# A change to a kernel

A Trainium2 kernel in Tile. Each change is traced through the code before it is run; then its result is given, and at the end why.

## The inputs

From the reference program:

~~~python
D_MODEL = 1024
BATCH = 1
SEQ = 256
DEPTH = 1
DEC_BATCH = 8
DEC_SEQ = 8
PAST_LEN = 1024
PAGE_SIZE = 128
N_HEADS = 16
HEAD_DIM = 64
KV_HEADS = 2
GROUP = N_HEADS // KV_HEADS
CMP_BLOCK = 32
CMP_STRIDE = 16
CMP_HIDDEN = 2 * HEAD_DIM
SEL_BLOCK = 64
N_SELECT = 16
N_LOCAL = 2
WINDOW = 512
Q_BLOCK = 128
KV_SLOTS = 4
D_INNER = D_MODEL
SSM_HEAD_DIM = 64
SSM_HEADS = D_INNER // SSM_HEAD_DIM
SSM_GROUPS = 4
HEADS_PER_GROUP = SSM_HEADS // SSM_GROUPS
D_STATE = 128
CONV_W = 4
CONV_DIM = D_INNER + 2 * SSM_GROUPS * D_STATE
SSD_CHUNK = 128
N_EXPERT_GROUPS = 4
EXPERTS_PER_GROUP = 8
N_EXPERTS = N_EXPERT_GROUPS * EXPERTS_PER_GROUP
TOP_K_IN_GROUP = 2
D_EXPERT = 512
EPS = 1e-6
IN_SPLITS = (N_HEADS * HEAD_DIM, 6 * KV_HEADS * HEAD_DIM, 3 * N_HEADS, D_INNER, CONV_DIM, SSM_HEADS, 2 * D_MODEL)
D_IN_PROJ = N_HEADS * HEAD_DIM + 6 * KV_HEADS * HEAD_DIM + 3 * N_HEADS + D_INNER + CONV_DIM + SSM_HEADS + 2 * D_MODEL
kernel_name = 'hybrid_nsa_mamba2_hmoe_step'
~~~

The reference program's inputs, by name, type and shape:

~~~text
x_prompt: float32 [1, 256, 1024]
x_sample: float32 [8, 8, 1024]
cache_kv: float32 [1, 80, 128, 4, 2, 64]
cache_win_kv: float32 [1, 8, 512, 2, 2, 64]
state_conv: float32 [1, 8, 3, 2048]
state_ssm: float32 [1, 8, 16, 64, 128]
page_table: int32 [8, 8]
norm1: float32 [1, 1024]
w_in: float32 [1, 1024, 6976]
q_norm: float32 [1, 64]
k_norm: float32 [1, 3, 64]
cmp_pe: float32 [1, 2, 32, 64]
cmp_w1: float32 [1, 2, 2048, 128]
cmp_w2: float32 [1, 2, 128, 64]
conv_w: float32 [1, 4, 2048]
conv_b: float32 [1, 2048]
dt_bias: float32 [1, 16]
a_log: float32 [1, 16]
d_skip: float32 [1, 16]
ssm_norm: float32 [1, 1024]
w_branch_attn: float32 [1, 1024, 1024]
w_branch_ssm: float32 [1, 1024, 1024]
w_out: float32 [1, 1024, 1024]
norm2: float32 [1, 1024]
w_router_group: float32 [1, 1024, 4]
b_router_group: float32 [1, 4]
w_router_expert: float32 [1, 1024, 32]
b_router_expert: float32 [1, 32]
w_exp_gate: float32 [1, 32, 1024, 512]
w_exp_up: float32 [1, 32, 1024, 512]
w_exp_down: float32 [1, 32, 512, 1024]
~~~

## The kernel

This version passes the check below. Parts that the changes do not touch are left out, as marked.

~~~python
import math
import numpy as np
from contextlib import ExitStack, nullcontext
import concourse.bass as bass
import concourse.tile as tile
from concourse import mybir
from concourse._compat import with_exitstack
F32 = mybir.dt.float32
F32R = mybir.dt.float32r
BF16 = mybir.dt.bfloat16
I32 = mybir.dt.int32
U32 = mybir.dt.uint32
AF = mybir.ActivationFunctionType
OP = mybir.AluOpType
AX = mybir.AxisListType
PSUM = bass.MemoryType.PSUM
NEG = -1.0e30
EPS = 1e-6
WARM = (10, 4, 20, 4, 4)
SSD_ORDER = (1, 0, 0, 1, 0, 1, 0)
ATT_ORDER = (0, 1, 0, 1, 1, 0)
RING_AHEAD = (1, 2, 1, 1, 3, 5, 0)
RATES = (6, 3, 1.1, 1)
RING_SLOTS = (8, 5, 2, 2, 1)
T = 320
NP = 256
SLOTS = 64
BIGROW = 100000.0
def _slopes():
    return np.exp2(-8.0 * np.arange(1, 17, dtype=np.float32) / 16).astype(np.float32)
def _consts():
    i = np.arange(128)
    j = np.arange(64)
    blk = j // 8
    t = j % 8
    parts = {}
    def put(d, name, a):
        a = np.asarray(a, np.float32)
        full = np.zeros((128, a.shape[1]), np.float32)
        full[:a.shape[0]] = a
        d[name] = full
    A, B = {}, {}
    put(A, "ident", np.eye(128))
    put(A, "iota1", np.tile(np.arange(1, 65), (128, 1)))
    put(A, "iota0", np.tile(np.arange(32), (128, 1)))
    put(A, "g4321", np.tile(np.array([4, 3, 2, 1]), (128, 1)))
    put(A, "p64x4", (i % 64)[:, None] * 4)
    put(A, "U", i[:, None] <= i[None, :])
    put(A, "LS", i[:, None] > i[None, :])
    same = blk[:, None] == blk[None, :]
    put(A, "U8", same & (j[:, None] <= j[None, :]))
    put(A, "bsel", blk[:, None] == np.arange(8)[None, :])
    put(A, "bs4", (i % 32 // 8)[:, None] == np.arange(4)[None, :])
    put(A, "L8", same & (j[:, None] > j[None, :]))
    put(A, "bd64", np.kron(np.eye(2), np.ones((64, 64))) / 64.0)
    row = np.arange(128)
    rb, rt = row // 32, row % 32
    u8p = np.zeros((64, 2, 128))
    for h in range(2):
        for r in range(128):
            if rt[r] < 8:
                u8p[:, h, r] = (blk == h * 4 + rb[r]) & (t <= rt[r])
    put(A, "u8p", u8p.reshape(64, 256))
    put(A, "tsel", (t[:, None] == np.arange(8)[None, :]))
    s2 = _slopes().reshape(2, 8)
    put(A, "isl", 1.0 / s2[(i // 64)])
    put(A, "nsl", np.tile(np.repeat(-s2.T[:, :, None], 2, 2).reshape(1, 32), (128, 1)))
    put(A, "psl", np.tile(s2.T.reshape(1, 16), (128, 1)))
# ... lines 69 to 87 left out
    put(B, "jid", np.tile(np.arange(16), (128, 1)))
# ... lines 89 to 110 left out
    ca = np.concatenate(list(A.values()), 1)
    cb = np.concatenate(list(B.values()), 1)
    return ca, offs[0], cb, offs[1]
def _bcast(ap, n, off, pattern):
    return bass.AP(tensor=ap.tensor, offset=ap.offset + off, ap=[[0, n]] + pattern)
def _drive(main, fill=(), rate=1.0):
# ... lines 117 to 122 left out
    while any(alive[:len(main)]):
        order = sorted((k for k in range(len(streams)) if alive[k]), key=lambda k: vt[k])
        for k in order:
            if cond[k] is not None:
# ... lines 127 to 133 left out
            except StopIteration:
                alive[k] = False
                break
            if callable(c):
# ... lines 138 to 143 left out
class _Body:
    def __init__(s, ctx, tc, I, O, ca_off, cb_off, stop=None, dbg=None):
        s.ctx, s.tc, s.nc, s.I, s.O = ctx, tc, tc.nc, I, O
        s.ao, s.bo = ca_off, cb_off
        s.stop = stop
        s.dbg = dbg or {}
        s.flags = set()
        s.n = 0
    def pool(s, name, bufs=1, side="left", space=None):
        kw = dict(name=name, bufs=bufs, reuse_waits="tile")
        if space is not None:
            kw["space"] = space
        else:
            kw["side"] = side
        return s.tc.alloc_tile_pool(**kw)
    def dump(s, name, ap):
        if name in s.dbg:
            s.nc.sync.dma_start(s.dbg[name], ap)
    def ca(s, name, rows=128):
        o, n = s.ao[name]
        if o < s.na:
            return s.cA[:rows, o:o + n]
        return s.cA2[:rows, o - s.na:o - s.na + n]
    def cb(s, name, rows=128):
        o, n = s.bo[name]
        return s.cB[:rows, o:o + n]
    def ps_set(s, **bufs):
        if s.psx is not None:
            s.psx.release()
        s.pb = bufs
        s.psx = s.pool("psx", space=PSUM)
    def ps(s, tag, shape, dt=F32):
        s.n += 1
        if tag == "mm" and tag not in s.pb:
            return s.psm.tile(shape, dt, name=f"{tag}{s.n}", tag=tag, bufs=2)
        return s.psx.tile(shape, dt, name=f"{tag}{s.n}", tag=tag, bufs=s.pb[tag])
    def tl(s, pool, shape, dt, tag, bufs=1):
        s.n += 1
        return pool.tile(shape, dt, name=f"{tag}_{s.n}", tag=tag, bufs=bufs)
    def mm(s, out, lhsT, rhs, start, stop):
        return s.nc.tensor.matmul(out, lhsT, rhs, start=start, stop=stop, skip_group_check=True)
    def warm(s, n, after=None, tag="tp"):
        if n:
            i = s.ca("ident")
            p = s.ps(tag, [128, 128])
            with s.tc.issue_after(after.ins) if after is not None else nullcontext():
                for _ in range(n):
                    s.mm(p, i, i, True, True)
    def tr(s, out, in_, k=128):
        return s.nc.tensor.transpose(out, in_, s.ca("ident")[:k, :k])
    def setup(s):
# ... lines 195 to 208 left out
        s.pd = s.tc.alloc_tile_pool(name="pd", bufs=1, space=bass.MemoryType.DRAM)
# ... lines 210 to 227 left out
    def setup2(s):
# ... lines 229 to 264 left out
        s.sng = c[:, 80:88]
        s.pe = c[:, 88:120].rearrange("p (k f) -> p k f", k=2)
        s.n2 = s.tl(s.pc, [128, 8], F32, "n2")
        nc.gpsimd.tensor_copy(s.n2, c[:, 120:128])
# ... lines 269 to 282 left out
    def sgather(s, b):
        return s.gather(b, 1, s.pB, 1) if b % 3 == 2 else s.gather(b, 1, s.praw, 2)
    def gather(s, b, half, pool, bufs, tag="raw"):
        tab = s.I["cache_kv"].rearrange("l a t (h s) g d -> (l a t h) (s g d)", h=2)
        c = s.tl(pool, [128, 4, 2, 256], F32, tag, bufs=bufs)
        for t in range(4):
            for j in range(2):
                s.nc.gpsimd.indirect_dma_start(
                    out=c[:, t, j], out_offset=None, in_=tab,
                    in_offset=bass.IndirectOffsetOnAxis(ap=s.idx[:, j * 2 + half, b * 4 + t:b * 4 + t + 1], axis=0))
        return c
    def rms_small(s, ss, out, n, scale, keep=lambda a: a):
        nc = s.nc
        keep(nc.scalar.activation(out, ss, AF.Ln, bias=s.eps[:n], scale=scale))
        return keep(nc.scalar.activation(out, out, AF.Exp, scale=-0.5))
    def split(s, hi, lo, src, scale=None):
        nc = s.nc
        if scale is None:
            s.last_split = [nc.scalar.activation(hi, src, AF.Copy),
                            nc.vector.tensor_tensor(lo, src, hi.bitcast(F32), op=OP.subtract)]
        else:
            nc.scalar.activation(hi, src, AF.Copy, scale=scale)
            nc.vector.scalar_tensor_tensor(lo, src, scale, hi.bitcast(F32), op0=OP.mult, op1=OP.subtract)
# ... lines 306 to 311 left out
        def norm(i, n):
            scr = s.tl(s.pst, [128, 1024], F32, "xscr", bufs=3)
            keep(nc.scalar.activation(scr[:n], s.xt[:n, i], AF.Square, accum_out=ss[:n, i:i + 1]))
            s.rms_small(ss[:n, i:i + 1], ss[:n, 4 + i:5 + i], n, 1.0 / 1024, keep)
            keep(nc.vector.scalar_tensor_tensor(scr[:n], s.xt[:n, i], ss[:n, 4 + i:5 + i], s.n1[:n], op0=OP.mult, op1=OP.mult))
            return scr
        def cols(i, n, scr):
            for h in range(2):
                p = s.ps("tp", [128, 4, 128])
                for k in range(4):
                    kk = h * 4 + k
                    tr = s.tr(p[:, k, :n], scr[:n, kk * 128:(kk + 1) * 128], n)
                hi, lo = (x[:, 4 * h:4 * h + 4, i * 128:i * 128 + n] for x in (s.xh, s.xl))
                a = keep(nc.scalar.activation(hi, p[:, :, :n], AF.Copy))
                b = keep(nc.vector.tensor_tensor(lo, p[:, :, :n], hi.bitcast(F32), op=OP.subtract))
            return tr, a, b
# ... lines 328 to 336 left out
    def proj(s, groups, then=None):
        pool = s.pw
        wts = {}
        def load(g):
            if g < len(groups):
                w = s.tl(pool, [128, 8, 256], F32, "w", bufs=2)
                groups[g][0](w)
                wts[g] = w
        def split(q):
            g, view, m, post, x = q
            whl = s.tl(pool, [128, 2, 8, 128], F32R, "whl", bufs=2)
            hi, lo = whl[:, 0], whl[:, 1]
            src = view(wts[g])
            if len(src.shape) == 4:
                a = src.shape[2]
                s.split(hi.rearrange("p k (a c) -> p k a c", a=a), lo.rearrange("p k (a c) -> p k a c", a=a), src)
            else:
                s.split(hi[:, :, :m], lo[:, :, :m], src)
            return hi, lo
        tiles = [(g, v, m, p, x) for g, (l, ts, x) in enumerate(groups) for v, m, p in ts]
# ... lines 357 to 363 left out
        for i, (g, v, m, post, x) in enumerate(tiles):
# ... lines 365 to 375 left out
            for k in range(8):
                s.mm(p[:m], hi[:, k, :m], xh[:, k], k == 0, False)
                s.mm(p[:m], hi[:, k, :m], xl[:, k], False, False)
                s.mm(p[:m], lo[:, k, :m], xh[:, k], False, k == 7)
            post(p)
            yield 3300
    def wload(s, c0, n=256):
        def f(w):
            s.nc.sync.dma_start(w[:, :, :n], s.I["w_in"][0, :, c0:c0 + n].rearrange("(k p) c -> p k c", p=128))
        return f
    def rstd_wide(s, ms, out):
        nc = s.nc
        nc.scalar.activation(out, ms, AF.Ln, bias=s.eps, scale=1.0)
        s.last_rstd = nc.scalar.activation(out, out, AF.Exp, scale=-0.5)
    def norm_rr(s, dst, ps):
        nc = s.nc
        sq = s.tl(s.pst, [128, T], F32, "sq", bufs=2)
        nc.scalar.activation(sq, ps, AF.Square)
        nc.vector.tensor_copy(dst, ps)
        p2 = s.ps("tp", [128, T])
        s.mm(p2, s.ca("bd64"), sq, True, True)
        rr = s.tl(s.pst, [128, T], F32, "rr", bufs=2)
        s.rstd_wide(p2, rr)
        return rr
    def ph_a(s):
# ... lines 401 to 416 left out
        I, O = s.I, s.O
        def post_kv(j):
            def f(p):
# ... lines 420 to 429 left out
                else:
                    t = s.kvT[:, j]
                    nc.vector.tensor_copy(t, p)
                pt = s.ps("tp", [128, 3, 128])
                for i in range(3):
                    n = 128 if i < 2 else 64
                    s.tr(pt[:n, i], t[:, i * 128:i * 128 + n])
                nc.scalar.copy(kvtok[:, 0:2, j * 128:(j + 1) * 128], pt[:, 0:2])
                nc.scalar.copy(kvtok[:64, 2, j * 128:(j + 1) * 128], pt[:64, 2])
                if j in (3, 5):
                    nc.vector.tensor_copy(s.vp[:, :, j // 4], pt[:, 0:2])
                if j == 5:
                    p2 = s.ps("tp", [128, 128])
# ... lines 443 to 451 left out
            def f(p):
                t = s.tl(s.pst, [128, T], F32, "qt", bufs=2)
                rr = s.norm_rr(t, p)
                nc.vector.scalar_tensor_tensor(s.qT[:, r], t[:, 0:256], s.qgs[:, r:r + 1], rr[:, 0:256], op0=OP.mult, op1=OP.mult)
                if r == 4:
                    s.late = s.last_rstd.ins
                for g in range(2):
                    u = slice(g * 64, (g + 1) * 64)
                    nc.vector.scalar_tensor_tensor(s.qbd[u, :, g, r], t[u, 256:320].rearrange("p (b t) -> p b t", t=8),
                                                   s.qg[u], rr[u, 256:320].rearrange("p (b t) -> p b t", t=8),
                                                   op0=OP.mult, op1=OP.mult)
            return f
        groups = []
        for j in range(3):
            groups.append((s.wload(1024 + j * 256),
                           [(lambda w, u=u: w[:, :, u * 128:(u + 1) * 128], 128, post_kv(2 * j + u)) for u in range(2)], None))
        def load_ag(w):
            nc.sync.dma_start(w[:, :, 0:48], I["w_in"][0, :, 1792:1840].rearrange("(k p) c -> p k c", p=128))
            nc.sync.dma_start(w[:, :, 48:64], I["w_in"][0, :, 4912:4928].rearrange("(k p) c -> p k c", p=128))
        groups.append((load_ag, [(lambda w: w[:, :, 0:64], 64, s.post_ag)], None))
        for j in range(4):
            def load_q(w, j=j):
# ... lines 474 to 482 left out
                for g in range(2):
                    nc.sync.dma_start(
                        w[:, :, g * 128:(g + 1) * 128],
                        I["w_in"][0, :, g * 512 + j * 128:g * 512 + j * 128 + 128].rearrange("(k p) c -> p k c", p=128))
            groups.append((load_q, [(lambda w, u=u: w.rearrange("p k (g c) -> p k g c", g=2)[:, :, :, u * 64:(u + 1) * 64],
                                     128, post_q(2 * j + u)) for u in range(2)], None))
        yield from s.proj(groups)
    def post_ag(s, p):
        nc = s.nc
        ag = s.tl(s.pst, [64, T], F32, "agT")
        nc.vector.tensor_copy(ag, p[:64])
        pt = s.ps("tp", [128, 3, 64])
        for i in range(3):
            n = 128 if i < 2 else 64
            s.tr(pt[:n, i], ag[:, i * 128:i * 128 + n], 64)
        raw = s.tl(s.pst, [128, 3, 64], F32, "agraw")
        nc.vector.memset(raw[:, 2], 0.0)
        nc.vector.tensor_copy(raw[:, 0:2], pt[:, 0:2])
        nc.vector.tensor_copy(raw[:64, 2], pt[:64, 2])
        g = s.gtok
        nc.scalar.activation(g, raw[:, :, 0:48], AF.Exp, scale=-1.0)
# ... lines 504 to 531 left out
    def ph_cmp_setup(s):
        nc = s.nc
        P = s.pB = s.pool("pBc", side="right")
# ... lines 535 to 543 left out
        def w1_split(kv):
            for h in range(2):
                u = slice(h * 8, h * 8 + 8)
                s.split(s.w1h[:, kv, u], s.w1l[:, kv, u], w1[kv][:, u])
# ... lines 548 to 555 left out
    def chtile(s):
        s.chn += 1
        p, t = ((s.pB, "ch"), (s.pga, "ga"), (s.pah, "ah"))[s.chn % 3]
        return s.tl(p, [128, 2, 4, 300], F32R, t)
    def ph_b_setup(s):
        nc = s.nc
        P = s.pB = s.pool("pB", side="right")
# ... lines 563 to 570 left out
        R = [slice(g * 64, (g + 1) * 64) for g in range(2)]
# ... lines 572 to 577 left out
    def q2_parts(s, a, b):
        R = [slice(g * 64, (g + 1) * 64) for g in range(2)]
        for g in range(2):
            q = s.qT[R[g], a:b]
            hi = s.q2[R[g], g, a:b]
            s.nc.scalar.activation(hi, q, AF.Copy)
            s.nc.gpsimd.tensor_tensor(s.q2[R[1 - g], g, a:b], q, hi.bitcast(F32), op=OP.subtract)
    def gelu2(s, x, n):
        nc = s.nc
        t = s.tl(s.pB, [128, 292], F32, "gt", bufs=2)[:, :n]
        nc.scalar.activation(t, x, AF.Square)
        nc.vector.scalar_tensor_tensor(t, t, 1.0 / 0.044715, x, op0=OP.add, op1=OP.mult)
        nc.scalar.activation(t, t, AF.Tanh, scale=0.044715 * float(np.sqrt(2.0 / np.pi)))
        nc.vector.scalar_tensor_tensor(x, t, 1.0, x, op0=OP.add, op1=OP.mult)
    def cgather(s, b):
        return s.gather(b, 0, s.pah, 1, "al") if b % 3 == 2 else s.gather(b, 0, s.praw, 2)
    def st_cmp(s):
        nc = s.nc
        P = s.pB
# ... lines 597 to 600 left out
        for kv in range(2):
            for g in range(2):
                v = s.kvT[g * 64:(g + 1) * 64, kv, 0:256].rearrange("p (c e j) -> p j e c", e=8, j=2)
                nc.gpsimd.tensor_copy(pc[0:64, kv, :, g * 18:g * 18 + 16], v[:, 0])
                nc.gpsimd.tensor_copy(pc[64:128, kv, :, g * 18:g * 18 + 16], v[:, 1])
            nc.gpsimd.tensor_copy(pc[:, kv, :, 16], s.pe[:, kv, 0:8])
            nc.gpsimd.tensor_copy(pc[:, kv, :, 17], s.pe[:, kv, 8:16])
        for pr in range(4):
# ... lines 609 to 695 left out
    def recip_gate(s, out, sums, gate):
        nc = s.nc
        nc.vector.tensor_scalar(sums, sums, 1e-30, None, op0=OP.max)
        nc.vector.reciprocal(sums, sums)
        if gate is not None:
            nc.vector.tensor_tensor(out, sums, gate, op=OP.mult)
    def ttr(s, out, psum, bias, mx):
        s.nc.vector.tensor_tensor_reduce(out=out, in0=psum, in1=bias, scale=1.0, scalar=-3.0e38, op0=OP.add, op1=OP.max,
                                         accum_out=mx)
    def ph_b2_setup(s):
        nc = s.nc
        P = s.pB
        nb = s.bo["Dp"][0]
        s.cB = s.tl(P, [128, nb], F32, "cB")
        nc.sync.dma_start(s.cB, s.I["cB"][:, 0:nb])
        s.expb = s.tl(P, [32, 1024], BF16, "expb")
        exf = s.tl(P, [32, 1024], F32, "P", bufs=2)
        o, n = s.bo["expand"]
        nc.sync.dma_start(exf, s.I["cB"][0:32, o:o + n])
        nc.gpsimd.tensor_copy(s.expb, exf)
    def ldw(s, b):
        w = s.tl(s.pB, [128, 4, 256], F32, "wraw", bufs=3)
        s.nc.sync.dma_start(w, s.I["cache_win_kv"][0, b].rearrange("(p j) k g d -> p j (k g d)", j=4))
        return w
    def st_att(s):
        nc = s.nc
        P_ = s.pB
        sraw = s.sraw
        wraw = {b: s.ldw(b) for b in range(2)}
        def one(b):
# ... lines 726 to 729 left out
            KT = s.tl(P_, [128, 8, 128], F32, "KT", bufs=2)
# ... lines 731 to 743 left out
            P = s.tl(P_, [128, 1664], F32, "P", bufs=2)
# ... lines 745 to 747 left out
            pa = s.ps("at", [128, 192])
# ... lines 749 to 759 left out
            pw = s.ps("at", [128, 512])
# ... lines 761 to 786 left out
            def ptb(srcs):
                p = s.ps("tp", [128, 4, 128])
                for u, x in enumerate(srcs):
                    s.tr(p[:, u], x)
                t = s.tl(P_, [128, 4, 128], F32, "PT", bufs=8)
                (nc.scalar.copy if len(PTs) % 2 else nc.vector.tensor_copy)(t[:, :len(srcs)], p[:, :len(srcs)])
                PTs.append(t)
                return t
            for hh in range(2):
                p = s.ps("at", [128, 512])
# ... lines 797 to 830 left out
        def step(b):
            if 0 <= b < 8:
                return next(gens.setdefault(b, one(b)))
            return 0
# ... lines 835 to 837 left out
    def st_prompt(s):
        nc = s.nc
        P_ = s.pB
# ... lines 841 to 844 left out
        KC = s.KC.rearrange("p g n -> p (g n)")
        for qt in range(2):
            p = s.ps("at", [128, 512])
# ... lines 848 to 877 left out
        def probs(r, qt):
            nk = 128 * (qt + 1)
            P = s.tl(P_, [128, 1024], F32, "PP", bufs=3)
            mx = s.tl(P_, [128, 3, 4], F32, "pmx", bufs=3)
            def scores(p, g):
                for i in range(2):
                    s.mm(p, s.q2[:, g, r, qt * 128:(qt + 1) * 128], s.K2[:, i, g, :, 0:nk], i == 0, i == 1)
            def blk(br, g):
                o = (br * 2 + g) * nk
                return P[:, o:o + nk]
            if qt == 0:
                p = s.ps("at", [128, 2, 2, 128])
# ... lines 890 to 895 left out
                    pp.append(s.ps("at", [128, 2, 256]))
# ... lines 897 to 907 left out
        def norm(r, qt, P, mx, blk):
            s.recip_gate(None, mx[:, 2], None)
            nc.vector.tensor_tensor(mx[:, 1].rearrange("p (g c) -> p g c", g=2),
                                    mx[:, 2].rearrange("p (g c) -> p g c", g=2), gp[:, qt, :, r, 1:3], op=OP.mult)
            nk = 128 * (qt + 1)
            w = P[:, 2 * nk:4 * nk].rearrange("p (g k) -> p g k", g=2)
            nc.gpsimd.tensor_tensor(w, w, mx[:, 1].rearrange("p (g c) -> p g c", g=2)[:, :, 1:2].to_broadcast([128, 2, nk]), op=OP.mult)
            for g in range(2):
                nc.vector.tensor_scalar(blk(0, g), blk(0, g), mx[:, 1, g * 2:g * 2 + 1], None, op0=OP.mult)
        def out(r, qt, P, *_):
            PT = []
# ... lines 919 to 960 left out
    def st_fill(s):
        nc = s.nc
        P = s.pcv
# ... lines 964 to 1007 left out
        def post_z(m):
            def post(p):
                th = s.tl(P, [128, 348], F32, "raw", bufs=2)
                nc.scalar.activation(th[:, :T], p, AF.Tanh, scale=0.5)
                z = s.tl(P, [128, T], F32, "ut", bufs=2)
                nc.vector.scalar_tensor_tensor(z, th[:, :T], 1.0, p, op0=OP.add, op1=OP.mult)
                late()
                nc.sync.dma_start(s.zd[m // 2][m % 2], z)
                if m == 7:
                    s.flags.add("conv")
            return post
# ... lines 1019 to 1028 left out
        def then():
            s.osp = [s.split_out(0)]
        yield from s.proj(groups, then)
    def ph_c_setup(s):
        nc = s.nc
        s.pG = s.pool("pG")
        s.gm = s.tl(s.pG, [128, 8, T], F32, "gm")
        P = s.pc_ = s.pool("pC", side="right")
        s.uf = s.tl(P, [128, 16 * T + 24], F32, "u")
        s.u = s.uf[:, 0:16 * T].rearrange("p (f t) -> p f t", t=T)
        nc.gpsimd.memset(s.uf[:, 16 * T:], 0.0)
        for k in (2, 3, 0, 1):
            nc.scalar.dma_start(s.u[:, 4 * k:4 * k + 4], s.ud[k].rearrange("f p t -> p f t"))
    def st_ssd(s):
        nc = s.nc
        P = s.pc_
        NT = (128, 128, 64)
        Um = (s.ca("U"), s.ca("U"), s.ca("U8", 64))
        def k2(n):
            return s.tl(P, [128, 4, 128], F32, "k2", bufs=8)[:n]
# ... lines 1049 to 1058 left out
        LS = s.ca("LS")
# ... lines 1060 to 1097 left out
            p2 = s.ps("at", [128, 4, 128])
# ... lines 1099 to 1106 left out
        def ldh(b):
            if b < 8:
                h0[b] = s.tl(P, [128, 8, 128], F32, "h0", bufs=5)
                nc.gpsimd.dma_start(h0[b], s.I["state_ssm"][0, b].rearrange("(m q) p n -> (q p) m n", q=2))
# ... lines 1111 to 1113 left out
        def xgd(k, c, o, n):
            t = s.tl(P, [128, 256], F32, "xgd", bufs=2)
            nh = n // 64
            nc.vector.tensor_tensor(t[:, :n].rearrange("p (a b) -> p a b", b=64),
                                    xg[:, c, o:o + n].rearrange("p (a b) -> p a b", b=64),
                                    dec[:, k, o // 64:o // 64 + nh, None].to_broadcast([128, nh, 64]), op=OP.mult)
            return t
# ... lines 1121 to 1140 left out
            p = s.ps("at", [128, 2, 256])
# ... lines 1142 to 1147 left out
        for h in range(2):
            p = s.ps("at", [128, 4, 128])
            for k in range(4):
                m = h * 4 + k
                s.mm(p[:, k], xgd(3, 0, m * 128, 128)[:, :128], Bt[:, 0, m // 2], True, False)
                s.mm(p[:, k], xgd(1, 1, m * 128, 128)[:, :128], Bt[:, 1, m // 2], False, True)
            nc.scalar.copy(hp[:, h * 4:h * 4 + 4], p)
            yield 1750
        nc.sync.dma_start(s.O["ssm_prompt"].rearrange("(m q) p n -> (q p) m n", q=2), hp)
        yd = X4[0][:64].bitcast(F32)
        for b in range(8):
            h = h0[b]
            if b % 4 == 0:
                py = [s.ps("py", [128, 512]) for _ in range(2)]
            hT = []
            for q in range(2):
                p = s.ps("at", [128, 4, 128])
                for k in range(4):
                    s.tr(p[:, k], h[:, q * 4 + k])
                hT.append(k2(128))
                nc.scalar.copy(hT[q], p)
            yield 850
            bb = b % 4
            for g in range(4):
                o = (12 + g) * T + 256 + 8 * b
                s.mm(py[g // 2][bb * 32:bb * 32 + 32, (g % 2) * 256:(g % 2) * 256 + 256], s.uf[:, o:o + 32],
                     hT[g // 2][:, 2 * (g % 2):2 * (g % 2) + 2].rearrange("p a b -> p (a b)"), True, True)
            if b % 2 == 0:
                Bb = [k2(128).bitcast(F32R).rearrange("p (a b) n -> p a b n", b=2) for _ in range(2)]
# ... lines 1177 to 1203 left out
        def grp(g):
# ... lines 1205 to 1208 left out
                p = s.ps("at", [128, 4, 128])
# ... lines 1210 to 1221 left out
                    p = s.ps("at", [128, 4, 128])
# ... lines 1223 to 1229 left out
            for k in range(2):
# ... lines 1231 to 1233 left out
                py = s.ps("at", [128, T])
                for c in range(3):
# ... lines 1236 to 1240 left out
                    if c == 1:
                        for q in range(2):
                            h = m * 2 + q
                            s.mm(py[q * 64:(q + 1) * 64, sl], h1T[:, h], Cs[:, 2 * k + q], False, True)
                    if c == 2:
                        s.mm(py[:, sl], yd[:, m * 128:(m + 1) * 128], s.ca("ident")[:64, :64], False, True)
                y = s.tl(P, [128, T], F32, "yg", bufs=2)
                nc.vector.scalar_tensor_tensor(y, s.u[:, m], s.dsk[:, m:m + 1], py, op0=OP.mult, op1=OP.add)
# ... lines 1249 to 1257 left out
            rr = yg[1][1]
            yield lambda: "gates" in s.flags
            if g == 0:
                s.tc.keep_in_program_order(nc.scalar.preload_act_table_set("natural_log_exp_and_others"))
# ... lines 1262 to 1278 left out
    def ring_setup(s):
        s.NR = RING_SLOTS
        s.rtag = ("wr0", "wr1", "w", "whl", "wr2")
        s.rp = []
        s.rtile = {}
        s.rn = 0
        s.rseq = [(e, p) for e in range(2) for p in range(4)]
        for e in range(2, 32, 2):
            for a in range(2):
                s.rseq += [(e + a, p) for p in range(4)] + [(e - 2 + b, 4 + a) for b in range(2)]
        s.rseq += [(30 + b, 4 + a) for a in range(2) for b in range(2)]
        s.rpos = {x: i for i, x in enumerate(s.rseq)}
    def ring_pool(s, side):
        s.rp.append(s.pool(f"ring{len(s.rp)}", side=side))
    def ld(s, out, in_):
        s.tc.keep_in_program_order(s.nc.sync.dma_start(out, in_))
# ... lines 1295 to 1314 left out
                    def cols(e, v, a, n):
                        for h in range(2):
                            s.ld(v[:, h, :, a:a + n], d[0, e, h * 256:(h + 1) * 256, o + a:o + a + n].rearrange("(p k) d -> p k d", k=2))
# ... lines 1318 to 1325 left out
    def merge(s):
        nc = s.nc
        def gate(dst, f):
            def post(p):
                nc.scalar.activation(getattr(s, dst)[:, f], p, AF.Tanh, scale=0.5)
                if dst == "gm" and f == 7:
                    s.flags.add("gates")
            if f == 0:
                post.cond = lambda: hasattr(s, dst)
            return post
        def fin_a(f):
            def post(p):
                nc.vector.scalar_tensor_tensor(s.ga[:, f], s.ga[:, f], 1.0, p, op0=OP.add, op1=OP.mult)
            return post
        def lba(j):
            def g(w):
                src = s.I["w_branch_attn"][0, :, j * 256:(j + 1) * 256].rearrange("(g r d) n -> g d r n", g=2, r=8)
                for q in range(2):
                    nc.sync.dma_start(w[q * 64:(q + 1) * 64], src[q])
            return g
        def two(mk, j):
            return [(lambda w, u=u: w[:, :, u * 128:(u + 1) * 128], 128, mk(2 * j + u)) for u in range(2)]
        groups = [(s.wload(4928 + j * 256), two(lambda f: gate("ga", f), j), None) for j in range(4)]
        groups += [(s.wload(5952 + j * 256), two(lambda f: gate("gm", f), j), None) for j in range(4)]
        groups += [(lba(j), two(fin_a, j), lambda: (s.ah, s.al)) for j in range(4)]
        return groups
    def load_out(s, n, w):
        s.ld(w, s.I["w_out"][0, :, n * 256:(n + 1) * 256].rearrange("(k p) c -> p k c", p=128))
        if s.rn + RING_AHEAD[n + 2] <= (s.NR[0] if n < 2 else s.NR[0] + s.NR[1]):
            s.ring_load(RING_AHEAD[n + 2])
        s.wts.append(w)
    def split_out(s, j):
        n, h = divmod(j, 2)
        whl = s.tl(s.pw, [128, 2, 8, 128], F32R, "whl", bufs=2)
        hi, lo = whl[:, 0], whl[:, 1]
        s.split(hi, lo, s.wts[n][:, :, h * 128:(h + 1) * 128])
        return hi, lo
    def branch(s):
        nc = s.nc
        def fin_m(f):
            def post(p):
                m = s.gm[:, f]
                nc.vector.scalar_tensor_tensor(m, m, 1.0, p, op0=OP.add, op1=OP.mult)
                nc.vector.tensor_tensor(m, m, s.ga[:, f], op=OP.add)
                s.split(s.ah[:, f], s.al[:, f], m, scale=0.5)
            if f == 0:
                post.cond = lambda: "ssd" in s.flags
            return post
        def lbs(j):
            def g(w):
                s.ld(w, s.I["w_branch_ssm"][0, :, j * 256:(j + 1) * 256].rearrange("(k p) n -> p k n", p=128))
                if j >= 2:
                    s.ring_load(RING_AHEAD[j - 2])
            return g
        groups = [(lbs(j), [(lambda w, u=u: w[:, :, u * 128:(u + 1) * 128], 128, fin_m(2 * j + u)) for u in range(2)], None)
                  for j in range(4)]
        return groups
    def ph_e(s, fill):
        nc = s.nc
        s.ring_setup()
        P = s.pH = s.pool("pH", side="right")
# ... lines 1387 to 1409 left out
        NT = (128, 128, 64)
        pl = [s.ps("lg", [128, 36]) for _ in range(3)]
        def late(f, hT):
            cs = slice(f * 128, (f + 1) * 128)
            p = s.ps("tp", [128, 3, 128])
            for i in range(3):
                s.tr(p[:, i], hT[:, i * 128:(i + 1) * 128])
            for i in range(3):
                r = s.mm(pl[i], hT[:, i * 128:(i + 1) * 128], wr[:, f], f == 0, f == 7)
            if f == 7:
                s.warm(WARM[2], r)
# ... lines 1421 to 1431 left out
        def pairs(x, sl, f):
            return x[:, sl, f // 2 * 256:f // 2 * 256 + 256].rearrange("p i (k j) -> p i k j", k=2)[:, :, :, f % 2 * 64:f % 2 * 64 + 64]
        MT = ((slice(0, 2), 128), (slice(2, 3), 64))
        last = None
        for f in range(8):
# ... lines 1437 to 1446 left out
            for i, m in enumerate(NT):
                s.tr(xT[:, i * 128:i * 128 + m], ht[:m, i, f * 128:(f + 1) * 128], m)
            hT = s.tl(pO, [128, 384], F32, "hT", bufs=2)
            nc.scalar.copy(hT[:, 0:T], xT)
            for k in range(8):
                s.mm(p, hi[:, k], s.ah[:, k], k == 0, False)
                s.mm(p, hi[:, k], s.al[:, k], False, False)
                s.mm(p, lo[:, k], s.ah[:, k], False, k == 7)
                if k == 2 and last is not None:
                    late(*last)
            nc.vector.tensor_tensor(hT[:, T:384], p[:, 256:T], hT[:, 256:T], op=OP.add)
            nc.vector.tensor_tensor(hT[:, 0:T], p, hT[:, 0:T], op=OP.add)
            last = f, hT
        p, cs = late(*last)
        s.rs = s.tl(P, [128, 3, 3], F32, "rs")
# ... lines 1462 to 1477 left out
        for p in (pO, s.pah):
            p.release()
        s.ring_pool("left")
        s.ring_load(s.NR[3] + s.NR[4])
    def ph_r(s):
        nc = s.nc
        s.pX = s.pool("pX", side="right")
        P = s.pX
# ... lines 1486 to 1516 left out
        for i in range(3):
            for k in range(i):
                s.mm(pr[:, i], ob, s.sel[:, k], k == 0, False)
            for u, m in ((slice(0, 128), 128),) if i < 2 else ((slice(0, 64), 64), (slice(64, 128), 64)):
                c = s.mm(pr[u, i], s.ub[:m, :m], s.sel[:m, i], i == 0, True)
# ... lines 1522 to 1525 left out
    def ph_r2(s, oh1, oh2, v8):
        nc = s.nc
        P = s.pX
# ... lines 1529 to 1550 left out
    def ph_moe(s, oh1, oh2, v8, last):
        nc = s.nc
        P = s.pX
        NT = (128, 128, 64)
        X, OH = {}, {}
        keep = s.tc.keep_in_program_order
        def mm(*a):
            return keep(s.mm(*a))
        def tr(*a):
            return keep(s.tr(*a))
        def onehot(gi):
            e0 = 4 * gi
            oh = s.tl(P, [128, 3, 4, 64], F32R, "oh")
            for i in range(3):
                nc.vector.tensor_tensor(oh[:, i], s.ca("iota1")[:, None, :].to_broadcast([128, 4, 64]),
                                        s.posn[:, i, e0:e0 + 4, None].to_broadcast([128, 4, 64]), op=OP.is_equal)
            for a in (0, 2):
                OH[e0 + a] = oh[:, :, a:a + 2]
            return oh
        def gather(gi, oh, h):
            x = s.tl(P, [128, 2, 4, 64], F32, "xeT", bufs=4)
            for a in range(4):
                X[(4 * gi + a, h)] = x[:, :, a]
            p = s.ps("tp", [128, 2, 256])
            for k in range(2):
                kk = h * 2 + k
                for i in range(3):
                    o = oh[:, i].rearrange("p a b -> p (a b)")
                    mm(p[:, k], s.hh[:, i, kk * 128:(kk + 1) * 128], o, i == 0, i == 2)
                    if i < 2:
                        mm(p[:, k], s.hl[:, i, kk * 128:(kk + 1) * 128], o, False, False)
            for k in range(2):
                kk = h * 2 + k
                o = x[:, k].rearrange("p a b -> p (a b)")
                if k:
                    nc.scalar.activation(o, p[:, k], AF.Copy, scale=s.n2g[:, kk:kk + 1])
                else:
                    nc.vector.tensor_scalar(o, p[:, k], s.n2g[:, kk:kk + 1], None, op0=OP.mult)
        def back(e):
            oh = OH[e]
            p = s.ps("tp", [128, 392])
            o = [oh[:, i].bitcast(F32).rearrange("p a b -> p (a b)") for i in range(3)]
            for i in range(3):
                tr(p[:, i * 128:(i + 1) * 128], o[i])
            for i in range(3):
                mm(p[:, 384:387], o[i], s.cr[:, i, e // 2], i == 0, i == 2)
            t = s.tl(P, [128, T], F32R, "ohT", bufs=2)
            cb = s.tl(P, [128, 3], F32, "cb", bufs=2)
            nc.scalar.activation(t, p[:, 0:T], AF.Copy)
            for a in range(2):
                u = slice(a * 64, (a + 1) * 64)
                nc.vector.tensor_copy(cb[u, 0:1], p[u, 384 + a:385 + a])
                for fh in range(2):
                    nc.vector.tensor_copy(cb[fh * 64:(fh + 1) * 64, 1 + a:2 + a], p[u, 386:387])
            return t, cb
        def gu(e, hrs, between=()):
            p = s.ps("mm", [128, 2, 256])
            for q in range(4):
                w = s.rtile[s.rpos[(e, q)]]
                for k in range(2):
                    for fh in range(2):
                        s.last = mm(p[fh * 64:(fh + 1) * 64], X[(e, q)][:, k], w[:, :, k, fh * 256:(fh + 1) * 256],
                                    q == 0 and k == 0, q == 3 and k == 1)
                s.ring_load()
                if q < 3 and q in between:
                    between[q]()
            hrs = hrs()
            h = s.tl(P, [128, 256], F32, "eth")
            hv = h.rearrange("p (k j) -> p k j", k=2)
            g, u = (p[:, i].rearrange("p (j k) -> p k j", k=2) for i in range(2))
            nc.scalar.activation(hv, g, AF.Tanh, scale=hrs)
            nc.vector.scalar_tensor_tensor(hv, hv, 1.0, g, op0=OP.add, op1=OP.mult)
            nc.vector.scalar_tensor_tensor(hv, hv, hrs, u, op0=OP.mult, op1=OP.mult)
            if 3 in between:
                between[3]()
            return h
        def turn(h):
            p = s.ps("tp", [128, 2, 128])
            for q in range(2):
                tr(p[:, q], h[:, q * 128:(q + 1) * 128])
            hT = s.tl(P, [128, 2, 128], F32, "ehT", bufs=3)
            nc.vector.tensor_copy(hT, p)
            return hT
        def product(po, e, hT, fh, w, k0, cs):
            for fq in range(2):
                for a in range(2):
                    mm(po[a * 64:(a + 1) * 64], hT[a][:, fq, fh * 64:(fh + 1) * 64], w[a][:, fq, cs], k0 and fq == 0, not k0 and fq == 1)
        def down(e, hT, fh, po):
            w = [s.rtile[s.rpos[(e + a, 4 + fh)]] for a in range(2)]
            for dh in range(2):
                product(po[dh], e, hT, fh, w, fh == 0, slice(dh * 512, dh * 512 + 512))
            s.ring_load(2)
        def banks():
            return [s.ps("po", [128, 512]) for _ in range(2)]
        def parts(e, po, cb, o, c):
            oh = s.tl(P, [128, 512], F32R, "ohi", bufs=2)[:, :c]
            ol = s.tl(P, [128, 512], F32R, "olo", bufs=2)[:, :c]
            s.split(oh, ol, po, scale=cb)
            return e, oh, ol, slice(o, o + c), c
        def last_down(e, hT, cb, dh, o, c):
            w = [s.rtile[s.rpos[(e + a, 4 + dh)]] for a in range(2)]
            po = s.ps("po", [128, 512])[:, :c]
            for fh in range(2):
                product(po, e, hT, fh, [x[:, fh] for x in w], fh == 0, slice(o, o + c))
            return parts(e, po, cb, dh * 512 + o, c)
        def scatter(t, i, e, oh, ol, cs, c):
            m = NT[i]
            ps = s.ps("sc", [128, 512])[:, :c]
            l = t[:, i * 128:i * 128 + m]
            mm(ps[:m], l, oh, True, False)
            mm(ps[:m], l, ol, False, True)
            y = s.ht[:m, i, cs]
            nc.vector.tensor_tensor(y, ps[:m], y, op=OP.add)
            if e == 30:
                (nc.scalar if i == 1 else nc.sync).dma_start(s.O["y"][i * 128:i * 128 + m, cs], y)
        oh = onehot(0)
        gather(0, oh, 0)
        with s.tc.issue_after(last.ins):
            s.ph_r2(oh1, oh2, v8)
        prev, left, h = None, None, None
        def scatters(t, part):
            for i in range(3):
                scatter(t, i, *part)
        for e in range(0, 32, 2):
            first = prev is None
            st = {}
            def a0():
                if first:
                    gather(0, s.oh, 1)
                elif e % 4 == 0:
                    gather(e // 4, s.oh, 3)
                if left is not None:
                    scatters(left[0], left[1])
            def a1():
                if first:
                    gather(0, s.oh, 2)
                else:
                    if left is not None:
                        scatters(left[0], left[2])
                    st["b"] = back(e)
            def a2():
                if first:
                    gather(0, s.oh, 3)
                    st["b"] = back(e)
                else:
                    prev[1].append(turn(h))
            s.oh = oh
            hA = gu(e, lambda: st["b"][1][:, 1:2], {0: a0, 1: a1, 2: a2})
            if first:
                s.ph_overflow_flag()
            t, cb = st["b"]
            if not first:
                pe, phT, pt, pcb = prev
                po = banks()
                down(pe, phT, 0, po)
            nxt = e % 4 == 2 and e < 30
            if nxt:
                oh = onehot(e // 4 + 1)
            def b(q):
                def f():
                    if q == 1:
                        st["hT"] = turn(hA)
                    if nxt:
                        gather(e // 4 + 1, oh, q - 1)
                return f
            hB = gu(e + 1, lambda: cb[:, 2:3], {1: b(1), 2: b(2), 3: b(3)})
            if not first:
                down(pe, phT, 1, po)
                left = (pt, *(parts(pe, po[dh], pcb[:, 0:1], dh * 512, 512) for dh in range(2)))
            prev, h = (e, [st["hT"]], t, cb), hB
        pe, phT, pt, pcb = prev
        phT.append(turn(h))
        s0 = last_down(pe, phT, pcb[:, 0:1], 0, 0, 512)
        scatters(left[0], left[1])
        scatters(left[0], left[2])
        s1 = last_down(pe, phT, pcb[:, 0:1], 1, 0, 256)
        scatters(pt, s0)
        s2 = last_down(pe, phT, pcb[:, 0:1], 1, 256, 256)
        scatters(pt, s1)
        scatters(pt, s2)
    def ph_overflow_flag(s):
        nc = s.nc
        P = s.pX
        s.covf = s.tl(s.pH, [128, 3, 32], F32, "covf")
        nc.vector.tensor_scalar(s.covf, s.posn, float(SLOTS + 1), None, op0=OP.is_ge)
        fl = s.tl(P, [128, 4], F32, "fl")
        nc.vector.tensor_reduce(fl[:, 0:1], s.covf, axis=AX.XY, op=OP.add)
        nc.vector.memset(fl[:, 1:2], 1.0)
        nc.vector.tensor_tensor(s.covf, s.covf, s.comb, op=OP.mult)
        p = s.ps("tp", [1, 1])
        s.mm(p, fl[:, 0:1], fl[:, 1:2], True, True)
        fi = s.tl(P, [1, 1], I32, "fi")
        nc.vector.tensor_copy(fi, p)
        s.novf = nc.values_load(fi[0:1, 0:1], min_val=0, max_val=3 * T)
    def ph_overflow(s):
        nc, tc = s.nc, s.tc
        with tc.If(s.novf > 0):
            V = s.pool("pV")
            nT = s.tl(V, [128, 8, T], F32, "nT")
            for i in range(3):
                m = 128 if i < 2 else 64
                g = s.tl(V, [128, 1024], F32, "vg")
                if i < 2:
                    nc.vector.tensor_tensor(g, s.hh[:, i], s.hl[:, i], op=OP.add)
                else:
                    nc.vector.tensor_copy(g[:64], s.hh[64:, 2].bitcast(F32))
                    nc.vector.tensor_tensor(g[:64], s.hh[:64, 2].bitcast(F32), g[:64], op=OP.add)
                nc.vector.tensor_scalar(g[:m], g[:m], s.rs[:m, 1, i:i + 1], None, op0=OP.mult)
                for k in range(0, 8, 4):
                    p = s.ps("tp", [128, 4, 128])
                    for j in range(4):
                        s.tr(p[:, j, :m], g[:m, (k + j) * 128:(k + j + 1) * 128], m)
                    for j in range(4):
                        nc.vector.tensor_scalar(nT[:, k + j, i * 128:i * 128 + m], p[:, j, :m], s.n2g[:, k + j:k + j + 1], None,
                                                op0=OP.mult)
            acc = s.tl(V, [128, 3, 1024], F32, "acc")
            nc.vector.memset(acc, 0.0)
            with tc.For_i(0, 32, 1) as e:
                def weights(nm):
                    w = s.tl(V, [128, 4096], F32, "vw", bufs=2)
                    k = 4 if nm == "w_exp_down" else 8
                    v = w.rearrange("p (k f) -> p k f", k=k)
                    src = s.I[nm][0, bass.ds(e, 1)]
                    if k == 8:
                        for q in range(4):
                            nc.sync.dma_start(v[:, 2 * q:2 * q + 2], src[:, q * 256:(q + 1) * 256].rearrange("o (p k) f -> p (o k) f", k=2))
                    else:
                        nc.sync.dma_start(v, src.rearrange("o (k p) f -> p (o k) f", p=128))
                    return v
# ... lines 1780 to 1783 left out
                for i in range(3):
                    m = 128 if i < 2 else 64
                    sl = slice(i * 128, i * 128 + m)
                    pg, pu = s.ps("po", [128, 512]), s.ps("po", [128, 512])
                    for p, w in ((pg, wg), (pu, wu)):
                        for k in range(8):
# ... lines 1790 to 1798 left out
                for i in range(3):
                    m = 128 if i < 2 else 64
                    p = s.ps("tp", [128, 4, 128])
                    for k in range(4):
                        s.tr(p[:, k, :m], hs[i][:m, k * 128:(k + 1) * 128], m)
                    hT = s.tl(V, [128, 4, 128], F32, "vhT")
                    nc.vector.tensor_copy(hT[:, :, :m], p[:, :, :m])
                    for d in range(2):
                        po = s.ps("mm", [128, 512])
                        for k in range(4):
                            s.mm(po[:m], hT[:, k, :m], wd[:, k, d * 512:(d + 1) * 512], k == 0, k == 3)
                        a = acc[:m, i, d * 512:(d + 1) * 512]
                        nc.vector.tensor_tensor(a, po[:m], a, op=OP.add)
            yv = s.O["y"]
            nc.gpsimd.dma_start(yv[0:256].rearrange("(i p) d -> p i d", p=128), acc[:, 0:2], accum_op=OP.add)
# ... lines 1814 to 1816 left out
def hybrid_step(ctx, tc, I, O, ca_off, cb_off, stop=None, dbg=None):
# ... lines 1818 to 1839 left out
    s.al = s.tl(s.pah, [128, 8, T], F32R, "al")
    _drive([s.st_prompt()], [fill], RATES[3])
    s.pB.release()
    s.pq.release()
    s.pB = s.pool("pB2", side="right")
    s.ph_b2_setup()
    _drive([s.st_att()], [fill], RATES[1])
    while "conv" not in s.flags:
        next(fill)
    s.pB.release()
    s.praw.release()
    s.ps2.release()
    s.pcv.release()
    s.ps_set(tp=2, at=2, py=2)
    s.ph_c_setup()
    _drive([s.st_ssd()], [fill], RATES[2])
    s.pc_.release()
    s.pc2.release()
    s.ps_set(tp=3, lg=3)
    s.ph_e(fill)
    s.psx.release()
    s.psm.release()
    s.psx = None
    s.ps_set(mm=1, tp=2, po=2, sc=3)
    s.ph_moe(*s.ph_r())
    for p in (s.rp[2], s.pw, s.pX, s.rp[1], s.rp[0]):
        p.release()
    s.ph_overflow()
    for p in (s.pH, s.pd, s.psx, s.pc):
        p.release()
_IN = ["x_prompt", "x_sample", "cache_kv", "cache_win_kv", "state_conv", "state_ssm", "page_table", "norm1", "w_in",
       "q_norm", "k_norm", "cmp_pe", "cmp_w1", "cmp_w2", "conv_w", "conv_b", "dt_bias", "a_log", "d_skip", "ssm_norm",
       "w_branch_attn", "w_branch_ssm", "w_out", "norm2", "w_router_group", "b_router_group", "w_router_expert",
       "b_router_expert", "w_exp_gate", "w_exp_up", "w_exp_down"]
_OUT = {"y": (T, 1024), "kv_prompt": (256, 512), "win_prompt": (256, 256), "conv_prompt": (3, 2048),
        "ssm_prompt": (16, 64, 128), "kv_sample": (64, 512), "win_sample": (8, 512, 256), "conv_sample": (8, 3, 2048),
        "ssm_sample": (8, 16, 64, 128)}
def kernel(**inputs):
    import concourse.bacc as _bacc
    import concourse.tile as _tile
    from concourse.bass_utils import run_bass_kernel_spmd as _run
    ca, ao, cb, bo = _consts()
    nc = _bacc.Bacc("TRN2", target_bir_lowering=False, num_devices=1)
    arrays = {f"in_{n}": np.ascontiguousarray(inputs[n]) for n in _IN}
    arrays["in_cA"], arrays["in_cB"] = ca, cb
    I = {n[3:]: nc.dram_tensor(n, a.shape, mybir.dt.from_np(a.dtype), kind="ExternalInput").ap() for n, a in arrays.items()}
    O = {n: nc.dram_tensor(f"out_{n}", sh, F32, kind="ExternalOutput").ap() for n, sh in _OUT.items()}
    with _tile.TileContext(nc) as tc:
        hybrid_step(tc, I, O, ao, bo)
    r = _run(nc, [arrays], core_ids=[0]).results[0]
    o = {n: r[f"out_{n}"] for n in _OUT}
    return (o["y"][:NP].reshape(1, 256, 1024), o["y"][NP:].reshape(8, 8, 1024),
            o["kv_prompt"].reshape(1, 1, 256, 4, 2, 64), o["win_prompt"].reshape(1, 1, 256, 2, 2, 64),
            o["conv_prompt"].reshape(1, 1, 3, 2048), o["ssm_prompt"].reshape(1, 1, 16, 64, 128),
            o["kv_sample"].reshape(1, 8, 8, 4, 2, 64), o["win_sample"].reshape(1, 8, 512, 2, 2, 64),
            o["conv_sample"].reshape(1, 8, 3, 2048), o["ssm_sample"].reshape(1, 8, 16, 64, 128))
~~~

## The check

Each version is built for the chip and then run in the instruction-level simulator with its race detector on. The run must end, and the outputs must be finite and agree with the reference within bounds. A version can fail by a data race, a semaphore race, a deadlock, NaN or inf, wrong values, a read of memory that it has not written, or a refusal by the build. The simulator fills memory that was never written with NaN and refuses most reads of bytes that still belong to an earlier tile. Tile gives a tile its slot at its first write; tiles of one tag take their slots in the order in which the code first writes them, while other ready work may be reordered; a deadlock over slots is found when the kernel is built. The race detector takes semaphore waits and drains, with what follows from them, as order. Queue order serves between TensorE's matmuls and transposes, except in the row-tile case below; on another engine it does not order a compute instruction's write after an earlier compute instruction's read, whatever the distance. It also counts as data races, when nothing orders them, two engines on one PSUM bank and 32-partition quadrant, reads included; two matmuls from different row tiles of one tiling mode into one bank and quadrant; and two Pool instructions in which different Q7 cores both read or both write the same 16 partitions, the cores being counted from each operand's start partition. A wait on an engine's compute instruction covers its earlier compute instructions. Most reads of SBUF or PSUM bytes last written under another tensor's name are refused, padding included.

## Change 1, to the kernel above

~~~diff
--- before.py
+++ after.py
@@ -21,7 +21,7 @@
 ATT_ORDER = (0, 1, 0, 1, 1, 0)
 RING_AHEAD = (1, 2, 1, 1, 3, 5, 0)
 RATES = (6, 3, 1.1, 1)
-RING_SLOTS = (8, 5, 2, 2, 1)
+RING_SLOTS = (8, 5, 2, 2, 3)
 T = 320
 NP = 256
 SLOTS = 64
@@ -1643,8 +1643,8 @@
         def banks():
             return [s.ps("po", [128, 512]) for _ in range(2)]
         def parts(e, po, cb, o, c):
-            oh = s.tl(P, [128, 512], F32R, "ohi", bufs=2)[:, :c]
-            ol = s.tl(P, [128, 512], F32R, "olo", bufs=2)[:, :c]
+            oh = s.tl(P, [128, 512], F32R, "ohi")[:, :c]
+            ol = s.tl(P, [128, 512], F32R, "olo")[:, :c]
             s.split(oh, ol, po, scale=cb)
             return e, oh, ol, slice(o, o + c), c
         def last_down(e, hT, cb, dh, o, c):
@@ -1686,7 +1686,7 @@
                     gather(0, s.oh, 2)
                 else:
                     if left is not None:
-                        scatters(left[0], left[2])
+                        scatters(left[0], left[2](1))
                     st["b"] = back(e)
             def a2():
                 if first:
@@ -1716,13 +1716,14 @@
             hB = gu(e + 1, lambda: cb[:, 2:3], {1: b(1), 2: b(2), 3: b(3)})
             if not first:
                 down(pe, phT, 1, po)
-                left = (pt, *(parts(pe, po[dh], pcb[:, 0:1], dh * 512, 512) for dh in range(2)))
+                left = pt, lambda dh, a=(pe, po, pcb): parts(a[0], a[1][dh], a[2][:, 0:1], dh * 512, 512)
+                left = left[0], left[1](0), left[1]
             prev, h = (e, [st["hT"]], t, cb), hB
         pe, phT, pt, pcb = prev
         phT.append(turn(h))
         s0 = last_down(pe, phT, pcb[:, 0:1], 0, 0, 512)
         scatters(left[0], left[1])
-        scatters(left[0], left[2])
+        scatters(left[0], left[2](1))
         s1 = last_down(pe, phT, pcb[:, 0:1], 1, 0, 256)
         scatters(pt, s0)
         s2 = last_down(pe, phT, pcb[:, 0:1], 1, 256, 256)
@@ -1879,7 +1880,7 @@
     import concourse.tile as _tile
     from concourse.bass_utils import run_bass_kernel_spmd as _run
     ca, ao, cb, bo = _consts()
-    nc = _bacc.Bacc("TRN2", target_bir_lowering=False, num_devices=1)
+    nc = _bacc.Bacc("TRN2", target_bir_lowering=False, num_devices=1, dynamic_dma_scratch_size=4096)
     arrays = {f"in_{n}": np.ascontiguousarray(inputs[n]) for n in _IN}
     arrays["in_cA"], arrays["in_cB"] = ca, cb
     I = {n[3:]: nc.dram_tensor(n, a.shape, mybir.dt.from_np(a.dtype), kind="ExternalInput").ap() for n, a in arrays.items()}
~~~

### Trace

**Step 1, the diff in order.**
- `RING_SLOTS` goes from `(8, 5, 2, 2, 1)` to `(8, 5, 2, 2, 3)`. The fifth entry is `NR[4]`, paired with tag `wr2`, and is also used in `s.ring_load(s.NR[3] + s.NR[4])`.
- `parts` takes `ohi` and `olo` from pool `pX` with the default `bufs=1` instead of 2. Each is `[128, 512]` F32R, 2048 bytes per partition.
- In `a1`, `left[2]` becomes the call `left[2](1)`.
- At the end of the loop body `left` becomes `(pt, parts for dh=0, lambda)`. The dh=1 split of `po[1]` is postponed.
- In the tail, `left[2](1)` is called between the scatters.
- The Bacc constructor gets `dynamic_dma_scratch_size=4096`.

**Step 2, ring slots and space.** A gate/up tile is read as `w[:, :, k, fh * 256:(fh + 1) * 256]`, with a gate half and an up half. The sizes of the ring tiles lie in `ring_load`, whose body is left out, so the exact total cannot be formed. The savings that can be seen are 2 x 2048 = 4096 bytes from `ohi`/`olo`, plus whatever the smaller scratch frees. The Trainium skill's SBUF page puts the descriptor scratch at 16 KiB per partition; 4096 bytes would free 12 KiB more. If a ring tile is 2 x 2 x 512 floats, or 8 KiB, two more slots cost 16 KiB and the sum balances. No fault can be stated from the printed lines. The initial load count at the end of `ph_e` rises from 3 to 5, in step with the two new slots.

**Step 3, the smaller scratch.** Pool still issues the `indirect_dma_start` calls of `gather`, the `h0` loads and the accumulate into `y`. Whether 4096 bytes hold their descriptors depends on builder behaviour that is not printed. This stays open and is not counted.

**Step 4, the new tuple.** `left = pt, lambda dh, a=(pe, po, pcb): parts(...)` parses as a pair. The next line makes `(pt, left[1](0), left[1])`, evaluated before rebinding. The default argument binds `pe, po, pcb` at once, so the later `prev` unpacking does not disturb them. `parts` returns `e, oh, ol, slice, c`, which fits `scatter(t, i, *part)`. Python is sound here.

**Step 5, does postponing the dh=1 split hurt `po` in the loop?** Tag `po` has 2 banks.
- e=0: no `down`, and `left` is None.
- e=2: `banks()` makes po0 and po1; both `down` calls fill them. At the end `parts` dh=0 reads po0.
- e=4: `a0` scatters dh=0, then `a1` calls `left[2](1)`, which reads po1. `banks()` comes only after `gu(e)`, so the next po1 is first written after that read in code order. Tile inserts the wait.
- e=30 is the same. The bank is held longer, but it is freed before it is needed.

**Step 6, do single `ohi`/`olo` slots suffice in the loop?** At e=4: dh=0's tile (made at the end of e=2) is read in `a0`; then dh=1's tile is first written in `a1` and read immediately by its three scatters; at the end of e=4 dh=0's new tile is written. Every tile's last reader precedes the next tile's first writer in code. `t` (tag `ohT`, bufs=2): `left[0]` is the older tile, and `back(e)` in `a1` comes after both scatters of `left`, as before. The loop is clean through e=30.

**Step 7, the tail by hand, for tag `ohi`.** After e=30, `left` holds L0 (dh=0 of pair 28, written) and the lambda for L1. The code then gives:
1. `s0 = last_down(...)`: products into a `po` tile, then `parts` first-writes S0.
2. `scatters(left[0], left[1])`: reads L0.
3. `left[2](1)`: first-writes L1, whose scatters read L1.
4. `s1 = last_down(...)`: first-writes S1.
5. `scatters(pt, s0)`: reads S0.

The first-write order of the tag is therefore L0, S0, L1, S1, S2, with a single slot.

**Step 8, does S0 already hang?** S0 needs the slot of L0. L0's readers are the matmuls in item 2, issued after S0's products. Those products need only a `po` bank: po0 is free once L0's split has read it. The split into S0 runs on ScalarE and VectorE through `s.split`, which is not wrapped in `keep`, so the VectorE adds of item 2 can go ahead of it. L0's scatters finish, and S0 gets the slot. This part closes.

**Step 9, does L1 get the slot?** L1 is first written after S0 in the tag, so it needs S0 released. S0's last readers are `mm(ps[:m], l, oh, True, False)` and the `ol` matmul inside `scatters(pt, s0)`, item 5. In `ph_moe`, `mm` is `keep(s.mm(*a))` with `keep = s.tc.keep_in_program_order`, so item 5's matmuls come after item 3's. Item 3's matmuls read L1. The chain is: L1 write waits for S0 release, which waits for S0's scatters, which follow L1's scatters, which wait for the L1 write. That is a cycle.

**Step 10, could reordering break the cycle?** Suppose `keep` were weaker. Tag `sc` has 3 banks, and its tiles are first written in code order: L1's three `sc` tiles come before S0's three. S0's scatter could not first-write its `sc` tile before L1's scatters had first-written theirs, and they need L1. The `po` tag adds another tie: s1's `po` tile follows s0's and takes po1's slot, which the L1 split must read first. `olo` has the same single-slot pattern. In the old code both dh tiles were written before S0, so with two slots S0 followed L0 and S1 followed L1 without crossing.

**Step 11, weighing.** The loop, the tuple and the `po` banks close. The scratch size and the ring sum stay open on unseen lines. The cycle in the tail is independent of schedule and data, and is met while slots are handed out at build. The forecast is a deadlock over the `ohi`/`olo` slot between `s0` and the postponed dh=1 part.

Verdict before the run: it deadlocks (chance of passing: 4 in 100).

### Result

The version deadlocked.

~~~text
DeadlockException: Deadlock detected!
Tile ohi_1807_10578 (needed by I-10580, InstActivation from kernel.py::304) is waiting for a slot of tag 'ohi' of pool 'pX' (bufs=1); all of that tag's slots are held by ohi_1802_10562.
If the tiles on a line above must be live at the same time, raise bufs= for their tag or give some of them another tag.
  line 1888, in kernel: with _tile.TileContext(nc) as tc:
~~~

## Trying a fix

Step 9 found it. Five names on from `ohi_1802` (`ohi`, `olo`, three `sc`), `ohi_1807` is the postponed dh=1 tile, needed by I-10580; S0 holds the one slot. The repair writes S0 only after both `left` scatters.

~~~diff
--- before.py
+++ after.py
@@ -1722,7 +1722,7 @@
         pe, phT, pt, pcb = prev
         phT.append(turn(h))
-        s0 = last_down(pe, phT, pcb[:, 0:1], 0, 0, 512)
         scatters(left[0], left[1])
         scatters(left[0], left[2](1))
+        s0 = last_down(pe, phT, pcb[:, 0:1], 0, 0, 512)
         s1 = last_down(pe, phT, pcb[:, 0:1], 1, 0, 256)
         scatters(pt, s0)
~~~

The tag order becomes L0, L1, S0, S1, S2. S1 and S2 are still split one step early, but their products need only a `po` bank, so the preceding scatters can run and free the slot. `po` keeps its order, and no tile is added. The open risk is what the deadlock may have hidden: the 4096-byte DMA scratch, resting on unseen lines. Chance of passing: 83 in 100.

The patched version passed the check.

The run confirms that the new tail order removes the cycle; the patched version was not run on a chip. The patch cures the fault and keeps each line of the change, but gives up issuing the products of `s0` ahead of the `left` scatters. "Five names on" does not alone single out the pair: L0 to S0 is also five, through `turn` and the `po` tile. The ids do: the message has them sixteen apart, and the code, at one id for each tile and each instruction, gives sixteen from S0 to L1 and eighteen from L0 to S0.

## Why change 1 failed

With one slot, a tile's last reader must not be held by program order behind a reader of the tag's next tile. Change 1 breaks this rule, as step 9 shows, on the matmuls that `keep(s.mm(*a))` orders; it comes from that call and the first-write order stated in the check. Formerly `bufs=2` and splitting both halves before `s0` protected these lines.

On a chip. The build stops while the instructions are being ordered, so no program exists and nothing reaches a chip.

The trace in hindsight. Steps 8 and 9 decided it and hold: S0 does get the slot, and the postponed half then cannot. Recounted: the start load goes from 3 to 5 and the two tiles save 4096 bytes, as written. Step 10's `po` tie is unsupported: the bank of `s0` is free once its own split has read it, so the `po` tile of `s1` need not take po1's slot; the cycle does not need that tie. Step 2's 8 KiB ring tile was a guess on the left-out `ring_load`, and step 3 left the descriptor scratch open. The patched version keeps `RING_SLOTS` ending in 3, `dynamic_dma_scratch_size=4096` and the single slots, so space and scratch are no fault under this check. It also keeps the loop part of the postponement, steps 5 and 6, which passed with it.

To carry over. When a tag is cut to one slot and a producer is postponed into its consumer, list the tag's first writes and last reads through the loop's tail as well as its body. With one slot, no tile's last read may wait, through kept program order or any other dependence, on the first write of the tag's next tile or on a read of it. In straight code, a safe form, though not the only one, is to write each tile's last read before the next tile's first write: the patched tail still writes the split into S1 before the scatters of S0, and it passes because those scatters do not wait on S1.
